# A change to a kernel

A Trainium2 kernel in raw Bass. Each change is traced through the code before it is run; then its result is given, and at the end why.

## The inputs

From the reference program:

~~~python
D_MODEL = 1024
BATCH = 1
SEQ = 256
DEPTH = 2
PLE_DIM = 256
D_FF = 2816
EPS = 1e-6
ROPE_THETA = 10000.0
RET_THETA = 10000.0
N_NORMS = 7
A_HEADS = 4
A_DK = 128
A_DV = 128
A_CHUNK = 64
B_Q_HEADS = 8
B_KV_HEADS = 2
B_HEAD_DIM = 64
B_WINDOW = 128
B_BLOCK = 128
C_HEADS = 4
C_DK = 256
C_DV = 512
C_CHUNK = 128
N_EVEN = (DEPTH + 1) // 2
N_ODD = DEPTH // 2
A_KW = A_HEADS * A_DK
A_VW = A_HEADS * A_DV
B_QW = B_Q_HEADS * B_HEAD_DIM
B_KW = B_KV_HEADS * B_HEAD_DIM
EVEN_SPLITS = [A_KW, 2 * A_KW, 2 * A_KW + A_VW, 2 * A_KW + 2 * A_VW, 2 * A_KW + 2 * A_VW + B_QW,
               2 * A_KW + 2 * A_VW + B_QW + B_KW]
EVEN_IN = 2 * A_KW + 2 * A_VW + B_QW + 2 * B_KW
EVEN_OUT = A_VW + B_QW
C_KW = C_HEADS * C_DK
C_VW = C_HEADS * C_DV
ODD_SPLITS = [C_KW, 2 * C_KW, 2 * C_KW + C_VW]
ODD_IN = 2 * C_KW + 2 * C_VW
ODD_OUT = C_VW
GRID_W = 64
CTX_LEN = 256
N_MIXERS = 3
POOL_WINDOWS = (2, 4, 8, 16)
POOL_GROUPS = 4
POOL_GW = D_MODEL // POOL_GROUPS
HEAD_DIM = 128
def setup_inputs(seed=0):
    out = dict(first_inputs(seed))
    for name, value in second_inputs(seed + 1).items():
        if name != "x":
            out[name + "_2"] = value
    return out
def setup_inputs(seed=0):
    import zlib
    import numpy as np
    out = dict(_drawn_inputs(seed))
    spreads = {}
    factors = {'hgrn_lb': 5.278,
     'ctx_2': 8.0,
     'ada_b_2': 2.848,
     'norm_g_2': 8.0,
     'pool_scale_2': 8.0,
     'attn_q_g_2': 8.0,
     'attn_k_g_2': 8.0,
     'final_g_2': 2.838}
    for name, (base, spread) in spreads.items():
        noise = np.random.default_rng([zlib.crc32(name.encode()), seed]).standard_normal(out[name].shape)
        drawn = base * np.exp(spread * noise) if base else spread * noise
        out[name] = __import__('jax').numpy.asarray(drawn.astype(out[name].dtype))
    for name, factor in factors.items():
        out[name] = (out[name] * factor).astype(out[name].dtype)
    return out
~~~

## The kernel

This version passes the check below. Parts that the changes do not touch are left out, as marked.

~~~python
from contextlib import ExitStack
import numpy as np
import concourse.bass as bass
from concourse import mybir
F32 = mybir.dt.float32
F32R = mybir.dt.float32r
I32 = mybir.dt.int32
ACT = mybir.ActivationFunctionType
ALU = mybir.AluOpType
AX_X = mybir.AxisListType.X
P = 128
D = 1024
KT = D // P
SEQ = 256
MT = SEQ // P
SLAB = 2048
NSLOT = 3
EPS = 1e-6
D_FF = 2816
FFN_STEPS = D_FF // 256
MLP_H = 4096
MLP_STEPS = MLP_H // 512
EVEN_IN = 2816
ODD_IN = 6144
ADA_W = 6 * D
ADA_T = ADA_W // P
N_NORMS = 7
C_IDENT, C_TRI, C_SUF, C_IND, C_SWA, C_INV, C_SEL, C_AX, C_END = np.cumsum(
# ... lines 29 to 64 left out
    def __init__(self):
        self.next, self.more = 0, 0
    def back(self, k):
        g = self.next - k
        return g % NSLOT, g // NSLOT + 1 + self.more
    def take(self):
        self.next += 1
        return self.back(1)
    def pairs(self, eng, n, body):
        with eng.Fori(0, n // 6) as t:
            self.more = 4 * t
            for u in range(6):
                body(6 * t + u, 4 + 2 * (u % 2))
        self.more = 0
        self.next += (n // 6 - 1) * 12
    def loop(self, eng, n, per, body):
        with eng.Fori(0, n // NSLOT) as t:
            self.more = per * t
            for u in range(NSLOT):
                body(NSLOT * t + u)
        self.more = 0
        self.next += (n // NSLOT - 1) * NSLOT * per
        for i in range(n - n % NSLOT, n):
            body(i)
def build(nc, T, out):
    with ExitStack() as ctx:
        def sb(name, shape, dt=F32):
            return ctx.enter_context(nc.sbuf_tensor(name, shape, dt))
        sems = {}
        def S(name):
            if name not in sems:
                sems[name] = ctx.enter_context(nc.semaphore(name))
            return sems[name]
# ... lines 98 to 127 left out
        ps = ctx.enter_context(nc.psum_tensor("ps", [P, 8, 512], F32))
        ident = const[:, C_IDENT:C_TRI]
        def acc(m):
            return ps[:, 2 * m:2 * m + 2, :].rearrange("p b n -> p (b n)")
        def bank(b):
            return ps[:, b, :]
        def region(a, *shape):
            n = int(np.prod(shape))
            names = "abcde"[:len(shape)]
            spec = f"p ({' '.join(names)}) -> p {' '.join(names)}"
            return arena[:, a:a + n].rearrange(spec, **dict(zip(names, shape)))
        def cut(ap, *shape):
            names = "abcde"[:len(shape)]
            spec = f"p ({' '.join(names)}) -> p {' '.join(names)}"
            return ap.rearrange(spec, **dict(zip(names, shape)))
        def over(ap, axis, n):
            v = ap.unsqueeze(axis)
            shape = list(v.shape)
            shape[axis] = n
            return v.to_broadcast(shape)
        def rows(w):
            return w.rearrange("(k p) n -> p k n", p=P)
        def dst(slot, k):
            return raw[:, slot, :].rearrange("p (k n) -> p k n", k=k)
        def halves(src, k):
            return [(src[:, i * k // 2:(i + 1) * k // 2, :],
                     lambda s, i=i: dst(s, k)[:, i * k // 2:(i + 1) * k // 2, :]) for i in range(2)]
        def ffn_up(l, which, half, j):
            w = T[f"ffn{which}_w_in"][l].rearrange("(k p) (u n) -> p k u n", p=P, u=2)
            return [(w[:, 4 * half:4 * half + 4, u, bass.ds(j * 256, 256)],
                     lambda s, u=u: raw[:, s, :].rearrange("p (k u n) -> p k u n", k=4, u=2)[:, :, u, :])
                    for u in range(2)]
        def wide(w, k0):
            return halves(rows(w)[:, bass.ds(k0, 2), :], 2)
        def block4(w, half, col):
            return halves(rows(w)[:, 4 * half:4 * half + 4, bass.ds(col, 512)], 4)
        def tall(w, col):
            return halves(rows(w)[:, :, bass.ds(col, 256)], 8)
        def ada_slab(run, i):
            return tall(T["ada_w_2"][run // 2], (run % 2) * 12 * 256 + i * 256)
# ... lines 168 to 181 left out
        PT = region(12032, 6, 512)
        r1 = region(12032, MT, 10, 32)
        r2 = region(12672, MT, 10, 32)
        LF = region(5632, MT, 512)
        EB = region(6656, MT, 512)
        ENB = region(7680, MT, 512)
        ED = region(8704, MT, 512)
# ... lines 189 to 216 left out
        PAD = 8
        A = region(6272, KT, SEQ + 2 * PAD)
        B = region(8448, KT, SEQ + 2 * PAD)
        C = region(10624, 6, SEQ + 2 * PAD)
# ... lines 221 to 223 left out
        YQK = region(4224, MT, 1536)
        YCK = region(7296, MT, 512)
        VL = region(0, MT, 512)
        VC = region(3200, MT, 512)
        xn_ctx_att = region(8320, MT, D)
        sq_l = region(10368, MT, 1536)
        sq_c = region(13440, MT, 512)
# ... lines 231 to 233 left out
        E = region(4224, 2, 4, 512)
        PT_a = region(8320, 2, 4, 4, P)
        OA = region(12416, MT, D)
        qk_g = cut(table[:, 0:256], 2, P)
# ... lines 238 to 242 left out
        ATT_SCALE = 128 ** -0.5
        def scale_of(l, j, v):
            return mod[:, l, j, v, :]
        def ada_of(l, part, v):
            return ada_t[:, l * ADA_T + part * KT:l * ADA_T + (part + 1) * KT, v]
        block = ctx.enter_context(nc.Block())
# ... lines 249 to 262 left out
            def load(what):
                slot, uses = ring.take()
                if not isinstance(uses, int) or uses > 1:
                    sp.wait_ge(S(f"lo{slot}"), 2 * (uses - 1))
                for src, view in what:
                    sp.dma_start(view(slot), src).then_inc(S(f"raw{slot}"), 16)
# ... lines 269 to 271 left out
                def step(i):
                    load(ffn_up(l, which, 0, i + 1))
                    load(ffn_up(l, which, 1, i + 1))
                    load(wide(wo, 2 * i))
                    load(ada_slab(run, i + 1))
# ... lines 277 to 282 left out
            def even():
                for kind, half, col in even_in:
                    w = T["even_w_in"][0]
                    load(block4(w, half, col) if kind == "b" else tall(w, col))
                for j in range(4):
                    load(wide(T["even_w_out"][0], 2 * j))
            def ple(l):
                load(wide(T["ple_w_proj"][l], 0))
                for j in range(4):
                    load(wide(T["ple_w_gate"][l], 2 * j))
            def odd():
                def chunk(c, _):
                    for half in range(2):
                        load(block4(T["odd_w_in"][0], half, c * 512))
                ring.pairs(sp, ODD_IN // 512, chunk)
                for j in range(8):
                    load(wide(T["odd_w_out"][0], 2 * j))
            def mlp(l):
                w1, w2 = T["mlp_w1_2"][l], T["mlp_w2_2"][l]
                def step(i):
                    load(block4(w1, 0, (i + 1) * 512))
                    load(block4(w1, 1, (i + 1) * 512))
                    load(wide(w2, 4 * i))
                    load(wide(w2, 4 * i + 2))
                load(block4(w1, 0, 0))
                load(block4(w1, 1, 0))
                ring.loop(sp, MLP_STEPS - 1, 4, step)
                load(wide(w2, 4 * MLP_STEPS - 4))
                load(wide(w2, 4 * MLP_STEPS - 2))
# ... lines 312 to 333 left out
        def _(pe):
            ring = Ring()
            n = {k: 0 for k in ("xt", "epi", "pj", "ada", "gain", "xn", "mlp")}
            def three(dst, a_hi, a_lo, slot, c0, width, start, stop):
                hi, lo = w_hi[:, slot, c0:c0 + width], w_lo[:, slot, c0:c0 + width]
                pe.matmul(dst, a_hi, hi, start=start, stop=False)
                pe.matmul(dst, a_hi, lo, start=False, stop=False)
                return pe.matmul(dst, a_lo, hi, start=False, stop=stop)
            def slab(slot, uses, half):
                pe.wait_ge(S(f"lo{slot}"), 2 * uses - 1 + half)
            def turn(dst, src, to=ident):
                k = src.shape[0]
                return pe.transpose(dst, src, to[0:k, 0:k])
            def xt_fill(src, order=(0, 1, 2, 3), of_h=False):
                for b in order:
                    if of_h and n["epi"] and b % 2 == 0:
                        pe.wait_ge(S("h_upd"), 4 * n["epi"] - 2 + b)
                    if b == 3 and n["ada"]:
                        pe.wait_ge(S("ada_cols"), n["ada"])
                    for k in range(2):
                        for m in range(MT):
                            c = (2 * b + k) * P
                            last = turn(ps[:, 4 + b, k * SEQ + m * P:k * SEQ + (m + 1) * P], src[:, m, c:c + P])
                    last.then_inc(S("xt_ps"), 1)
                    n["xt"] += 1
# ... lines 359 to 374 left out
            def add_rows(a_hi, a_lo, k0, first, final, out0=0, sig0="acc0"):
                slot, uses = ring.take()
                for k in range(2):
                    slab(slot, uses, k)
                    for m in range(MT):
                        for h in range(2):
                            last = three(bank(out0 + 2 * m + h), a_hi[:, k0 + k, m * P:(m + 1) * P],
                                         a_lo[:, k0 + k, m * P:(m + 1) * P], slot, k * 1024 + h * 512, 512,
                                         first and k == 0, final and k == 1)
                        if final and k == 1 and m == 0:
                            last.then_inc(S(sig0), 1)
                    last.then_inc(S(f"used{slot}"), 1)
            def acc_is_free():
                if n["epi"]:
                    pe.wait_ge(S("acc_free"), 4 * n["epi"])
            def clear(b0):
                for b in range(b0, b0 + 4):
                    pe.matmul(bank(b), zeros[:, 0:P], zeros[:, :], start=True, stop=False)
            def hidden(tag, j, tiles):
                pe.wait_ge(S(tag + "h1"), 2 * j + 2)
                for b in range(tiles // 2):
                    for k in range(2):
                        for m in range(MT):
                            c = (2 * b + k) * P
                            last = turn(ps[:, 6 + b, k * SEQ + m * P:k * SEQ + (m + 1) * P], h1[:, m, c:c + P])
                    last.then_inc(S(tag + "ht_ps"), 1)
            def ada_product(j):
                if not isinstance(j, int) or j > 0:
                    pe.wait_ge(S("ada_cols"), j)
                slot, uses = ring.take()
                for k in range(KT):
                    if k % 4 == 0:
                        slab(slot, uses, k // 4)
                    for w in (w_hi, w_lo):
                        last = pe.matmul(ps[:, 7, 0:256], s4[:, k, :], w[:, slot, k * 256:(k + 1) * 256],
                                         start=k == 0 and w is w_hi, stop=k == KT - 1 and w is w_lo)
                    if k % 4 == 3:
                        last.then_inc(S(f"used{slot}"), 1)
            def ada_turn(j):
                pe.wait_ge(S("ada_row"), j + 1)
                for t in range(2):
                    last = pe.matmul(ps[:, 7, 256 + 2 * t:258 + 2 * t], ada_rows[0:4, t * P:(t + 1) * P],
                                     const[0:4, C_SEL:C_AX], start=True, stop=True)
                last.then_inc(S("ada_ps"), 1)
# ... lines 419 to 428 left out
                def step(i):
                    hidden("f_", base + i, 2)
                    up(4, "f_up0")
                    ada_turn(ada + i)
                    pe.wait_ge(S("f_ht"), base + i + 1)
                    add_rows(ht_hi, ht_lo, 0, False, False)
                    ada_product(ada + i + 1)
# ... lines 436 to 444 left out
            def chunk(c, wait_xt=False):
                if c >= 2:
                    pe.wait_ge(S("pj_act"), n["pj"] + c - 1)
                    pe.wait_ge(S("pj_dve"), n["pj"] + c - 1)
                up(4 + 2 * (c % 2), "pj0", wait_xt)
            pe.wait_ge(S("const_in"), 16)
# ... lines 451 to 462 left out
            s_last, uses = ring.take()
            pe.wait_ge(S("pj_act"), 4)
            pe.wait_ge(S("pj_dve"), 4)
            for half in range(2):
                slab(s_last, uses, half)
# ... lines 468 to 488 left out
            pe.wait_ge(S("e_kT"), 1)
            pe.wait_ge(S("pj_act"), 6)
            pe.wait_ge(S("pj_dve"), 6)
            for o in range(2):
                q_rows = slice(64 * o, 64 * o + 64)
# ... lines 494 to 602 left out
            def odd_chunk(c, b):
                pe.wait_ge(S("pj_act"), c + n["pj"] - 1)
                pe.wait_ge(S("pj_dve"), c + n["pj"] - 1)
                up(b, "pj0")
            ring.pairs(pe, ODD_IN // 512, odd_chunk)
            n["pj"] += 12
            for m in range(MT):
                pe.wait_ge(S("o_rope"), 2 * (m + 1))
                pe.wait_ge(S("pj_act"), n["pj"])
                for b in range(4):
                    for j in range(4):
# ... lines 614 to 635 left out
            yo = Yo[:, :, 4096:6144]
            for part in range(2):
                pe.wait_ge(S("o_y"), 4 * (part + 1))
                if part == 0:
                    xt_fill(yo[:, :, 0:1024])
                    pe.wait_ge(S("o_y"), 8)
# ... lines 642 to 645 left out
                for j in range(4):
                    add_rows(xt_hi, xt_lo, 2 * j, False, part == 1 and j == 3)
            n["epi"] += 1
            ffn(3)
            ple(1)
            def wait_xn():
                n["xn"] += 1
                pe.wait_ge(S("xn_act"), n["xn"])
                pe.wait_ge(S("xn_dve"), n["xn"])
            def gain_row():
                acc_is_free()
                n["gain"] += 1
                pe.wait_ge(S("diag"), n["gain"])
                for b in range(2):
                    last = pe.matmul(bank(b), ones, diag[:, 4 * b:4 * b + 4].rearrange("p k c -> p (k c)"),
                                     start=True, stop=True)
                last.then_inc(S("gain_ps"), 1)
# ... lines 663 to 671 left out
                def down(i, final):
                    pe.wait_ge(S("m_ht"), base + i + 1)
                    add_rows(ht_hi, ht_lo, 0, False, False)
                    add_rows(ht_hi, ht_lo, 2, False, final)
                def step(i):
                    hidden("m_", base + i, 4)
                    up(4, "m_up0")
                    down(i, False)
# ... lines 680 to 703 left out
                n["epi"] += 1
            pe.wait_ge(S("p_t"), 8)
            mlp(xn_lat)
            mlp(xn_ctx)
            wait_xn()
            xt_fill(xn_lat, of_h=True)
            gain_row()
            for c in range(6):
                if c == 4:
                    pe.wait_ge(S("pj_act"), n["pj"] + 4)
                    pe.wait_ge(S("pj_dve"), n["pj"] + 4)
                    wait_xn()
                    xt_fill(xn_ctx_att)
                chunk(c, wait_xt=c in (0, 4))
            n["pj"] += 6
            pe.wait_ge(S("gain_set"), n["gain"])
            pe.wait_ge(S("a_rope"), 1)
            for b in range(4):
                for k in range(2):
                    for m in range(MT):
                        c = (2 * b + k) * P
                        last = turn(ps[:, b, k * SEQ + m * P:k * SEQ + (m + 1) * P], YQK[:, m, c:c + P])
                last.then_inc(S("a_q_ps"), 1)
            pe.wait_ge(S("pj_act"), n["pj"])
            pe.wait_ge(S("a_kc"), 1)
            for v, (src, c0) in enumerate(((YCK, 0), (YQK, 1024))):
                for g in range(4):
                    for m in range(MT):
                        c = c0 + g * P
                        at = (g % 2) * SEQ + m * P
                        last = turn(ps[:, 4 + 2 * v + g // 2, at:at + P], src[:, m, c:c + P])
                last.then_inc(S("a_k_ps"), 1)
            pe.wait_ge(S("a_qT"), 4)
            pe.wait_ge(S("a_kT"), 2)
            def scores(b):
                if b >= 2:
                    pe.wait_ge(S("a_oa"), b - 1)
                for j in range(4):
                    h = 4 * (b % 2) + j
                    q = qT_a[:, h, (b // 2) * P:(b // 2 + 1) * P]
                    for v in range(2):
                        last = pe.matmul(ps[:, h, v * SEQ:(v + 1) * SEQ], q, kT_a[:, v, h // 2, :],
                                         start=True, stop=True)
                last.then_inc(S("a_sc"), 1)
            def weigh(b):
                g0 = 4 * (b % 2)
                for j in range(4):
                    pe.wait_ge(S("a_e"), 4 * b + j + 1)
                    for k in range(4):
                        last = turn(ps[:, g0 + j, k * P:(k + 1) * P], E[:, b % 2, j, k * P:(k + 1) * P])
                    last.then_inc(S("a_pT"), 1)
                pe.wait_ge(S("a_PTa"), 2 * b + 2)
                pe.wait_ge(S("a_PTd"), 2 * b + 2)
                for j in range(4):
                    c = ((g0 + j) // 2) * P
                    for k in range(4):
                        val = (VC, VL)[k // 2][:, k % 2, c:c + P]
                        last = pe.matmul(ps[:, g0, j * P:(j + 1) * P], PT_a[:, b % 2, j, k, :], val,
                                         start=k == 0, stop=k == 3)
                last.then_inc(S("a_o"), 1)
            scores(0)
            scores(1)
            weigh(0)
            scores(2)
            weigh(1)
            scores(3)
            weigh(2)
            weigh(3)
            pe.wait_ge(S("a_oa"), 4)
            xt_fill(OA)
            clear(0)
            pe.wait_ge(S("xt_ready"), n["xt"])
            for j in range(4):
                add_rows(xt_hi, xt_lo, 2 * j, False, j == 3)
            n["epi"] += 1
            mlp(xn_lat)
        @block.scalar
        def _(act):
            ring = Ring()
            n = {k: 0 for k in ("xt", "sq", "epi", "pj", "gain", "mlp")}
            def split():
                slot, uses = ring.take()
                act.wait_ge(S(f"raw{slot}"), 32 * uses)
                for half in range(2):
                    if not isinstance(uses, int) or uses > 1:
                        act.wait_ge(S(f"used{slot}"), 2 * uses - 3 + half)
                    c = slice(half * 1024, half * 1024 + 1024)
                    act.activation(w_hi[:, slot, c], raw[:, slot, c], ACT.Copy).then_inc(S(f"hi{slot}"), 1)
            def xt_turn(scale=None, bias=None, order=(0, 1, 2, 3)):
                for b in order:
                    act.wait_ge(S("xt_ps"), n["xt"] + 1)
                    n["xt"] += 1
                    if scale is None:
                        last = act.activation(t_buf[:, 2 * b:2 * b + 2, :], cut(bank(4 + b), 2, SEQ), ACT.Copy)
                    else:
                        for k in range(2):
                            kt = 2 * b + k
                            last = act.activation(t_buf[:, kt, :], ps[:, 4 + b, k * SEQ:(k + 1) * SEQ], ACT.Identity,
                                                  bias=0.0 if bias is None else bias[:, kt:kt + 1],
                                                  scale=scale[:, kt:kt + 1])
                    last.then_inc(S("xt_t"), 1)
            def squares(src, scale=1.0):
                for m in range(MT):
                    if n["sq"] or m:
                        act.wait_ge(S("ssq"), 2 * n["sq"] + m)
                    act.activation(junk, src(m), ACT.Square, scale=scale,
                                   accum_out=ssq[:, n["sq"] % 4, m:m + 1]).then_inc(S("ssq"), 1)
                n["sq"] += 1
            def wait_used(k):
                slot, uses = ring.back(k)
                act.wait_ge(S(f"used{slot}"), 2 * uses)
            def acc_when_done(m):
                if m == 0:
                    act.wait_ge(S("acc0"), n["epi"] + 1)
                else:
                    wait_used(3)
                return acc(m)
            def gain_of(l, j):
                c = (l * N_NORMS + j) * KT
                return norm_t[:, c:c + KT]
            def ada_row():
                act.activation(ada_rows[:, :], ps[0:4, 7, 0:256], ACT.Copy).then_inc(S("ada_row"), 1)
# ... lines 826 to 835 left out
                def swish(j, k_back):
                    for m in range(MT):
                        if m == 0:
                            act.wait_ge(S("f_up0"), j + 1)
                        else:
                            wait_used(k_back)
                        act.activation(sg[:, m, 0:256], ps[:, 4 + m, 0:256], ACT.Silu,
                                       scale=rstd[:, k, m:m + 1]).then_inc(S("f_sg"), 1)
                def turned(j):
                    act.wait_ge(S("f_ht_ps"), j + 1)
                    act.activation(ht_hi[:, 0:2, :], cut(bank(6), 2, SEQ), ACT.Copy).then_inc(S("f_ht_hi"), 1)
                    wait_used(3)
                    ada_row()
# ... lines 849 to 852 left out
                def step(i):
                    turned(base + i)
                    split()
                    split()
                    swish(base + i + 1, 3)
                    split()
                    split()
# ... lines 860 to 878 left out
            for c in range(5):
                split()
                act.wait_ge(S("pj0"), n["pj"] + c + 1)
                act.activation(Ye[:, 0, c * 512:(c + 1) * 512], bank(4 + 2 * (c % 2)), ACT.Copy,
                               scale=rstd[:, k, 0:1]).then_inc(S("pj_act"), 1)
                split()
            act.wait_ge(S("pj0"), n["pj"] + 6)
            act.activation(Ye[:, 0, 2560:2816], ps[:, 6, 0:256], ACT.Copy,
                           scale=rstd[:, k, 0:1]).then_inc(S("pj_act"), 1)
            n["pj"] += 6
            split()
            act.wait_ge(S("pj_dve"), n["pj"])
            act.activation(Ye[:, :, 0:512], Ye[:, :, 0:512], ACT.Silu).then_inc(S("e_silu"), 1)
            act.activation(Ye[:, :, 1536:2048], Ye[:, :, 1536:2048], ACT.Silu).then_inc(S("e_silu"), 1)
# ... lines 893 to 919 left out
            act.wait_ge(S("e_o"), 1)
            act.activation(EB, ps[:, 2:4, :], ACT.Square).then_inc(S("e_osq"), 1)
            xt_turn(order=(0, 1))
            for _ in range(3):
# ... lines 924 to 938 left out
                def z_when_done(m):
                    act.wait_ge(S("z_ready"), 2 * l + m + 1)
                    return z_s[:, m, :]
# ... lines 942 to 951 left out
            def odd_chunk(c, b):
                split()
                act.wait_ge(S("pj0"), c + n["pj"] + 1)
                act.activation(Yo[:, 0, bass.ds(c * 512, 512)], bank(b), ACT.Copy,
                               scale=rstd[:, k, 0:1]).then_inc(S("pj_act"), 1)
                split()
            ring.pairs(act, ODD_IN // 512, odd_chunk)
            n["pj"] += 12
            act.wait_ge(S("pj_dve"), n["pj"])
            act.wait_ge(S("pj_act"), n["pj"])
            for m in range(MT):
                act.activation(Yo[:, m, 4096:6144], Yo[:, m, 4096:6144], ACT.Silu).then_inc(S("o_silu"), 1)
# ... lines 964 to 968 left out
            for h in range(4):
                for m in range(MT):
                    act.wait_ge(S("o_o"), 2 * h + m + 1)
                    i = 2 * h + m
                    if i >= 4:
                        act.wait_ge(S("o_ssq"), i - 3)
                    act.activation(cut(tmp[:], 4, 512)[:, i % 4], bank((4, 6, 0, 2)[h] + m), ACT.Square,
                                   accum_out=ssq_h[:, 8 + 2 * h + m:9 + 2 * h + m]).then_inc(S("o_ssq"), 1)
            act.wait_ge(S("o_ssq"), 8)
            for part in range(2):
                xt_turn()
                for _ in range(3 if part == 0 else 4):
                    split()
            squares(acc_when_done)
# ... lines 983 to 985 left out
            def norm(h, epilogues, xn):
                act.wait_ge(S("h_upd"), 4 * epilogues)
                k = n["sq"] % 4
                squares(lambda m: h[:, m, :])
                act.wait_ge(S("rstd"), n["sq"])
                act.activation(xn[:, 0, :], h[:, 0, :], ACT.Copy, scale=rstd[:, k, 0:1]).then_inc(S("xn_act"), 1)
            def gain_copy():
                n["gain"] += 1
                act.wait_ge(S("gain_ps"), n["gain"])
                act.activation(gain[:], acc(0), ACT.Copy).then_inc(S("gain_set"), 1)
# ... lines 996 to 1003 left out
                def turned(j):
                    act.wait_ge(S("m_ht_ps"), 2 * j + 2)
                    act.activation(ht_hi[:], cut(ps[:, 6:8, :].rearrange("p b n -> p (b n)"), 4, SEQ),
                                   ACT.Copy).then_inc(S("m_ht_hi"), 1)
                def relu(j, k_back):
                    for m in range(MT):
                        if m == 0:
                            act.wait_ge(S("m_up0"), j + 1)
                        else:
                            wait_used(k_back)
                        act.activation(relu_s[:, m, :], bank(4 + m), ACT.Relu).then_inc(S("m_relu"), 1)
                def step(i):
                    turned(base + i)
                    split()
                    split()
                    relu(base + i + 1, 3)
                    split()
                    split()
# ... lines 1022 to 1036 left out
                for b in range(4):
                    act.wait_ge(S("p_ps"), 4 * v + b + 1)
                    for k in range(2):
                        kt = 2 * b + k
                        last = act.activation(A[:, kt, PAD:PAD + SEQ], ps[:, 4 + b, k * SEQ:(k + 1) * SEQ],
                                              ACT.Identity, bias=ada_of(0, 0, v)[:, kt:kt + 1],
                                              scale=scale_of(0, 0, v)[:, kt:kt + 1])
                    last.then_inc(S("p_t"), 1)
                gain_copy()
                n["epi"] += 1
            norm(h_lat, 9, xn_lat)
            mlp(0, 0, ahead=(h_ctx, 10, xn_ctx))
            mlp(0, 1, ahead=(h_lat, 11, xn_lat))
            xt_turn(scale_of(1, 0, 0), ada_of(1, 0, 0))
            gain_copy()
            split()
            norm(h_ctx, 12, xn_ctx_att)
            to = [YQK[:, 0, 0:512], YQK[:, 0, 512:1024], YQK[:, 0, 1024:1536], VL[:, 0], YCK[:, 0], VC[:, 0]]
            for c in range(6):
                if c == 4:
                    xt_turn(scale_of(1, 0, 1), ada_of(1, 0, 1))
                    act.wait_ge(S("pj_dve"), n["pj"] + 4)
                    act.wait_ge(S("pj_act"), n["pj"] + 4)
                    act.activation(sq_l, YQK, ACT.Square).then_inc(S("a_sq"), 1)
                split()
                act.wait_ge(S("pj0"), n["pj"] + c + 1)
                act.activation(to[c], bank(4 + 2 * (c % 2)), ACT.Copy).then_inc(S("pj_act"), 1)
                split()
            act.wait_ge(S("pj_dve"), n["pj"] + 5)
            act.wait_ge(S("pj_act"), n["pj"] + 5)
            act.activation(sq_c[:, 0, :], YCK[:, 0, :], ACT.Square)
            act.activation(sq_c[:, 1, :], YCK[:, 1, :], ACT.Square).then_inc(S("a_sq"), 1)
            n["pj"] += 6
            for b in range(2):
                act.wait_ge(S("a_q_ps"), b + 1)
                act.activation(qT_a[:, 2 * b:2 * b + 2, :], cut(bank(b), 2, SEQ), ACT.Copy).then_inc(S("a_qT"), 1)
            act.wait_ge(S("a_k_ps"), 1)
            act.activation(kT_a[:, 0], cut(ps[:, 4:6, :].rearrange("p b n -> p (b n)"), 4, SEQ),
                           ACT.Copy).then_inc(S("a_kT"), 1)
            def exps(b):
                act.wait_ge(S("a_mx"), b + 1)
                for j in range(4):
                    c = 4 * b + j
                    act.activation(E[:, b % 2, j, :], bank(4 * (b % 2) + j), ACT.Exp, bias=anm[:, c:c + 1],
                                   scale=ATT_SCALE, accum_out=asm[:, c:c + 1]).then_inc(S("a_e"), 1)
            def turned_weights(b):
                for j in (0, 2):
                    act.wait_ge(S("a_pT"), 4 * b + j + 1)
                    act.activation(PT_a[:, b % 2, j], cut(bank(4 * (b % 2) + j), 4, P),
                                   ACT.Copy).then_inc(S("a_PTa"), 1)
            exps(0)
            exps(1)
            turned_weights(0)
            exps(2)
            turned_weights(1)
            exps(3)
            turned_weights(2)
            turned_weights(3)
            xt_turn()
            for _ in range(3):
                split()
            n["epi"] += 1
            norm(h_lat, 13, xn_lat)
            mlp(1, 0, last=True)
            act.wait_ge(S("h_upd"), 4 * 14)
            squares(lambda m: h_lat[:, m, :])
        @block.vector
        def _(dve):
            ring = Ring()
            n = {k: 0 for k in ("xt", "sq", "epi", "pj", "ple", "step", "gain", "mlp")}
            TT = dve.tensor_tensor
            def step(ins):
                n["step"] += 1
                ins.then_inc(S("dve_step"), 1)
                dve.wait_ge(S("dve_step"), n["step"])
            def split():
                slot, uses = ring.take()
                for half in range(2):
                    c = slice(half * 1024, half * 1024 + 1024)
                    dve.wait_ge(S(f"hi{slot}"), 2 * uses - 1 + half)
                    TT(w_lo[:, slot, c], raw[:, slot, c], w_hi[:, slot, c].bitcast(F32),
                       ALU.subtract).then_inc(S(f"lo{slot}"), 1)
            def xt_split(order=(0, 1, 2, 3)):
                for b in order:
                    dve.wait_ge(S("xt_t"), n["xt"] + 1)
                    n["xt"] += 1
                    kk = slice(2 * b, 2 * b + 2)
                    step(dve.tensor_copy(xt_hi[:, kk, :], t_buf[:, kk, :]))
                    TT(xt_lo[:, kk, :], t_buf[:, kk, :], xt_hi[:, kk, :].bitcast(F32),
                       ALU.subtract).then_inc(S("xt_ready"), 1)
            def epilogue(src, scaled=True, target=None):
# ... lines 1128 to 1132 left out
                for half in range(2):
                    c = slice(512 * half, 512 * half + 512)
                    for m in range(MT):
                        ins = dve.scalar_tensor_tensor(cut(tmp[:], 2, MT, 512)[:, half, m], src(m)[:, c], rstd[:, k, m:m + 1],
# ... lines 1137 to 1149 left out
            def ada_cols(at):
                dst = ada_t[:, bass.ds(at, 2), :] if not isinstance(at, int) else ada_t[:, at:at + 2, :]
                dve.tensor_copy(dst, cut(ps[:, 7, 256:260], 2, 2)).then_inc(S("ada_cols"), 1)
# ... lines 1153 to 1162 left out
                def gated(j):
                    for m in range(MT):
                        dve.wait_ge(S("f_sg"), 2 * j + m + 1)
                        dve.scalar_tensor_tensor(h1[:, m, 0:256], ps[:, 4 + m, 256:512], rstd[:, k, m:m + 1],
                                                 sg[:, m, 0:256], ALU.mult, ALU.mult).then_inc(S("f_h1"), 1)
                def ht_low(j):
                    dve.wait_ge(S("f_ht_hi"), j + 1)
                    TT(ht_lo[:, 0:2, :], cut(bank(6), 2, SEQ), ht_hi[:, 0:2, :].bitcast(F32),
                       ALU.subtract).then_inc(S("f_ht"), 1)
                def step(i):
                    ht_low(base + i)
                    split()
                    dve.wait_ge(S("ada_ps"), ada + i + 1)
                    ada_cols(2 * ada + 2 * i)
                    split()
                    gated(base + i + 1)
                    split()
                    split()
# ... lines 1181 to 1207 left out
            for c in range(5):
# ... lines 1209 to 1213 left out
                dve.tensor_scalar(Ye[:, 1, c * 512:(c + 1) * 512], bank(5 + 2 * (c % 2)), rstd[:, k, 1:2], None,
                                  ALU.mult).then_inc(S("pj_dve"), 1)
                split()
            slot, uses = ring.back(3)
            dve.wait_ge(S(f"used{slot}"), 2 * uses)
            dve.tensor_scalar(Ye[:, 1, 2560:2816], ps[:, 7, 0:256], rstd[:, k, 1:2], None,
                              ALU.mult).then_inc(S("pj_dve"), 1)
            n["pj"] += 6
            split()
            dve.wait_ge(S("pj_act"), n["pj"])
            dve.wait_ge(S("pj_dve"), n["pj"])
            dve.wait_ge(S("rope_set"), 2)
            qk = Ye[:, :, 2048:2688].rearrange("p m (h x d) -> p m h x d", h=10, x=2)
            x1, x2 = qk[:, :, :, 0, :], qk[:, :, :, 1, :]
            cos, sin = over(rope_cos[:, :, 0:32], 2, 10), over(rope_sin[:, :, 0:32], 2, 10)
            TT(rot[:, :, :, 0, :], x1, cos, ALU.mult)
            TT(r1, x2, sin, ALU.mult)
# ... lines 1231 to 1239 left out
            step(TT(top, lb_in[:, 0], lb_in[:, 1], ALU.max))
            TT(lb_in, lb_in, over(top, 1, 2), ALU.subtract).then_inc(S("e_lb_in"), 1)
            dve.wait_ge(S("e_qk_ps"), 3)
            dve.tensor_copy(kT, cut(bank(2), 2, SEQ)).then_inc(S("e_kT"), 1)
# ... lines 1244 to 1343 left out
            def odd_chunk(c, b):
                split()
                slot, uses = ring.back(3)
                dve.wait_ge(S(f"used{slot}"), 2 * uses)
                dve.tensor_scalar(Yo[:, 1, bass.ds(c * 512, 512)], bank(b + 1), rstd[:, k, 1:2], None,
                                  ALU.mult).then_inc(S("pj_dve"), 1)
                split()
            ring.pairs(dve, ODD_IN // 512, odd_chunk)
            n["pj"] += 12
            dve.wait_ge(S("pj_act"), n["pj"])
            dve.wait_ge(S("pj_dve"), n["pj"])
            t1, t2 = ropet[:, 0], ropet[:, 1]
            for m in range(MT):
# ... lines 1357 to 1404 left out
            def xn_tile1(h, epilogues, xn):
                dve.wait_ge(S("h_upd"), 4 * epilogues)
                k = n["sq"] % 4
                n["sq"] += 1
                dve.wait_ge(S("rstd"), n["sq"])
                dve.tensor_scalar(xn[:, 1, :], h[:, 1, :], rstd[:, k, 1:2], None, ALU.mult).then_inc(S("xn_dve"), 1)
            def gain_diag(g):
                if n["gain"]:
                    dve.wait_ge(S("gain_ps"), n["gain"])
                else:
                    dve.wait_ge(S("ones_set"), 1)
                n["gain"] += 1
                TT(diag, over(ident, 1, KT), g.unsqueeze(2).to_broadcast([P, KT, P]), ALU.mult).then_inc(S("diag"), 1)
            def last_slab(k):
                slot, uses = ring.back(k)
                return f"used{slot}", 2 * uses
            def gated_add(h, gains, done):
                dve.wait_ge(S("gain_set"), gains)
                dve.wait_ge(S("acc0"), n["epi"] + 1)
                for half in range(2):
                    c = slice(512 * half, 512 * half + 512)
                    for m in range(MT):
                        if half == 0 and m == 1:
# ... lines 1428 to 1442 left out
                def squared_relu(j):
                    for m in range(MT):
                        dve.wait_ge(S("m_relu"), 2 * j + m + 1)
                        TT(h1[:, m, :], bank(4 + m), relu_s[:, m, :], ALU.mult).then_inc(S("m_h1"), 1)
                def ht_low(j):
                    dve.wait_ge(S("m_ht_hi"), j + 1)
                    TT(ht_lo[:], cut(ps[:, 6:8, :].rearrange("p b n -> p (b n)"), 4, SEQ), ht_hi[:].bitcast(F32),
                       ALU.subtract).then_inc(S("m_ht"), 1)
                def step(i):
                    ht_low(base + i)
                    split()
                    split()
                    squared_relu(base + i + 1)
                    split()
                    split()
# ... lines 1458 to 1470 left out
            def pool_sums(v):
                dve.wait_ge(S("p_t"), 4 * (v + 1))
                w = SEQ + 2 * PAD
                step(TT(B[:, :, 1:w], A[:, :, 0:w - 1], A[:, :, 1:w], ALU.add))
                step(TT(C[:, :, 2:w - 1], B[:, 2:8, 1:w - 2], B[:, 2:8, 3:w], ALU.add))
                step(TT(B[:, 4:8, 4:w - 3], C[:, 2:6, 2:w - 5], C[:, 2:6, 6:w - 1], ALU.add))
                step(TT(C[:, 4:6, 8:w - 8], B[:, 6:8, 4:w - 12], B[:, 6:8, 12:w - 4], ALU.add))
                out_v = pooled[v]
                for g, sums in enumerate((B[:, 0:2], C[:, 0:2], B[:, 4:6], C[:, 4:6])):
                    last = TT(out_v[:, 2 * g:2 * g + 2, :], sums[:, :, PAD:PAD + SEQ], over(inv_cnt[:, g], 1, 2), ALU.mult)
                step(last)
                TT(out_v, out_v, A[:, :, PAD:PAD + SEQ], ALU.subtract).then_inc(S("pooled"), 1)
# ... lines 1483 to 1493 left out
            xn_tile1(h_ctx, 12, xn_ctx_att)
            to = [YQK[:, 1, 0:512], YQK[:, 1, 512:1024], YQK[:, 1, 1024:1536], VL[:, 1], YCK[:, 1], VC[:, 1]]
            def head_norm(y, sq, nsq, cols, heads):
                dve.wait_ge(S("a_sq"), nsq)
                dve.tensor_reduce(ssq_h[:, cols], cut_heads(sq), AX_X, ALU.add).then_inc(S("ssq_h"), 1)
                dve.wait_ge(S("rstd_h"), 5 + nsq)
                yh = cut_heads(y)
                step(TT(yh, yh, rstd_h[:, cols].unsqueeze(2).to_broadcast([P, heads, P]), ALU.mult))
            def cut_heads(y):
                return y.rearrange("p m (h d) -> p (m h) d", d=P)
            def norm_lat():
                dve.wait_ge(S("qk_g_in"), 32)
                head_norm(YQK, sq_l, 1, slice(8, 32), 24)
                qs = YQK[:, :, 0:1024].rearrange("p m (h d) -> p m h d", d=P)
                ks = YQK[:, :, 1024:1536].rearrange("p m (h d) -> p m h d", d=P)
                for m in range(MT):
                    TT(qs[:, m], qs[:, m], over(qk_g[:, 0], 1, 8), ALU.mult)
                    last = TT(ks[:, m], ks[:, m], over(qk_g[:, 1], 1, 4), ALU.mult)
                step(last)
            def rope_lat():
                for m in range(MT):
                    x = YQK[:, m].rearrange("p (h s x d) -> p h s x d", h=12, s=2, x=2)
                    x1, x2 = x[:, :, :, 0, :], x[:, :, :, 1, :]
                    tab = cut(const[:, C_AX + m * P:C_AX + (m + 1) * P], 2, 2, 32)
                    cos, sin = over(tab[:, 0], 1, 12), over(tab[:, 1], 1, 12)
                    TT(rope_t[:, 0], x2, sin, ALU.mult)
                    step(TT(rope_t[:, 1], x1, sin, ALU.mult))
                    TT(x1, x1, cos, ALU.mult)
                    step(TT(x2, x2, cos, ALU.mult))
                    TT(x1, x1, rope_t[:, 0], ALU.subtract)
                    last = TT(x2, x2, rope_t[:, 1], ALU.add)
                    if m == 0:
                        step(last)
                last.then_inc(S("a_rope"), 1)
            for c in range(6):
                if c == 4:
                    xt_split()
                    norm_lat()
                if c == 5:
                    rope_lat()
                split()
                slot, uses = ring.back(3)
                dve.wait_ge(S(f"used{slot}"), 2 * uses)
                dve.tensor_copy(to[c], bank(5 + 2 * (c % 2))).then_inc(S("pj_dve"), 1)
                split()
            n["pj"] += 6
            dve.wait_ge(S("a_rope"), 1)
            head_norm(YCK, sq_c, 2, slice(0, 8), 8)
            kc8 = cut_heads(YCK)
            TT(kc8, kc8, over(qk_g[:, 1], 1, 8), ALU.mult).then_inc(S("a_kc"), 1)
            for b in range(2, 4):
                dve.wait_ge(S("a_q_ps"), b + 1)
                dve.tensor_copy(qT_a[:, 2 * b:2 * b + 2, :], cut(bank(b), 2, SEQ)).then_inc(S("a_qT"), 1)
            dve.wait_ge(S("a_k_ps"), 2)
            dve.tensor_copy(kT_a[:, 1], cut(ps[:, 6:8, :].rearrange("p b n -> p (b n)"), 4, SEQ)).then_inc(S("a_kT"), 1)
            def maxima(b):
                c = slice(4 * b, 4 * b + 4)
                dve.wait_ge(S("a_sc"), b + 1)
                g0 = 4 * (b % 2)
                step(dve.tensor_reduce(amx[:, c], ps[:, g0:g0 + 4, :], AX_X, ALU.max))
                dve.tensor_scalar(anm[:, c], amx[:, c], -ATT_SCALE, None, ALU.mult).then_inc(S("a_mx"), 1)
            def turned_weights(b):
                for j in (1, 3):
                    dve.wait_ge(S("a_pT"), 4 * b + j + 1)
                    dve.tensor_copy(PT_a[:, b % 2, j], cut(bank(4 * (b % 2) + j), 4, P)).then_inc(S("a_PTd"), 1)
            def normed_out(b):
                c = slice(4 * b, 4 * b + 4)
                dve.wait_ge(S("a_e"), 4 * b + 4)
                step(dve.reciprocal(ard[:, c], asm[:, c]))
                dve.wait_ge(S("a_o"), b + 1)
                TT(cut(OA[:, b // 2, (b % 2) * 512:(b % 2) * 512 + 512], 4, P), cut(bank(4 * (b % 2)), 4, P),
                   ard[:, c].unsqueeze(2).to_broadcast([P, 4, P]), ALU.mult).then_inc(S("a_oa"), 1)
            maxima(0)
            maxima(1)
            turned_weights(0)
            normed_out(0)
            maxima(2)
            turned_weights(1)
            normed_out(1)
            maxima(3)
            turned_weights(2)
            normed_out(2)
            turned_weights(3)
            normed_out(3)
            xt_split()
            for _ in range(3):
                split()
            gated_add(h_lat, n["gain"], last_slab(3))
            xn_tile1(h_lat, 13, xn_lat)
            mlp(1, 0, h_lat, last=True)
            k = n["sq"] % 4
            n["sq"] += 1
            dve.wait_ge(S("final_g_in"), 16)
            dve.wait_ge(S("rstd"), n["sq"])
            for m in range(MT):
                dve.scalar_tensor_tensor(out_t[:, m], h_lat[:, m], rstd[:, k, m:m + 1], final_g, ALU.mult,
                                         ALU.mult).then_inc(S("out_ready"), 1)
        @block.gpsimd
        def _(pool):
            n = {k: 0 for k in ("sq", "epi", "step")}
            def step(ins):
                n["step"] += 1
                ins.then_inc(S("pool_step"), 1)
                pool.wait_ge(S("pool_step"), n["step"])
            def token_scale(factor=1.0):
                k = n["sq"] % 4
                n["sq"] += 1
                pool.wait_ge(S("ssq"), 2 * n["sq"])
                step(pool.tensor_scalar(rstd[:, k, :], ssq[:, k, :], 1.0 / (D * factor ** 2), EPS / factor ** 2,
                                        ALU.mult, ALU.add))
                pool.tensor_tensor(rstd[:, k, :], rstd[:, k, :], minus_half[:, 0:MT],
                                   ALU.pow).then_inc(S("rstd"), 1)
            def head_scale(cols, width):
                step(pool.tensor_scalar(rstd_h[:, cols], ssq_h[:, cols], 1.0 / width, EPS, ALU.mult, ALU.add))
                pool.tensor_tensor(rstd_h[:, cols], rstd_h[:, cols], minus_half[:, cols],
                                   ALU.pow).then_inc(S("rstd_h"), 1)
            def load_gain(l, j):
                if n["epi"]:
                    pool.wait_ge(S("h_upd"), 4 * n["epi"])
                n["epi"] += 1
                pool.dma_start(gain[:], T["norm_g"][l, j].partition_broadcast(P)).then_inc(S("gain_in"), 16)
# ... lines 1615 to 1627 left out
            turns = region(8200, MT, 160)
            part = region(8600, MT, 160)
            step(pool.tensor_copy(posf, pos_i[:]))
            ang = rope_sin
# ... lines 1632 to 1635 left out
            for quarter, dst in ((0.25, rope_cos), (0.0, rope_sin)):
# ... lines 1637 to 1639 left out
                for j, c in enumerate(two_pi):
                    step(pool.tensor_scalar(part, turns, c, None, ALU.mult))
                    step(pool.tensor_tensor(dst[:], ang[:] if j == 0 else dst[:], part, ALU.subtract))
                if quarter:
                    step(pool.tensor_scalar(dst[:], dst[:], 1.5707963267948966, None, ALU.add))
                step(pool.tensor_scalar(dst[:], dst[:], 3.1415925, -3.1415925, ALU.min, ALU.max))
            pool.tensor_copy(posf, posf).then_inc(S("rope_ang"), 1)
            def after_ffn(l, j, factor=0.5):
                token_scale(factor)
                load_gain(l, j)
            after_ffn(0, 3)
            token_scale()
            pool.wait_ge(S("ssq_h"), 1)
            head_scale(slice(0, 8), 128)
            token_scale()
            pool.dma_start(p_in, T["p"][0, 0].rearrange("(m p) d -> p m d", p=P)).then_inc(S("p_in"), 16)
# ... lines 1656 to 1666 left out
            for h in range(4):
                pool.wait_ge(S("o_ssq"), 2 * (h + 1))
                head_scale(slice(8 + 2 * h, 10 + 2 * h), 512)
            token_scale()
            pool.dma_start(p_in, T["p"][1, 0].rearrange("(m p) d -> p m d", p=P)).then_inc(S("p_in"), 16)
# ... lines 1672 to 1683 left out
            pool.wait_ge(S("pooled"), 2)
            pool.dma_start(qk_g[:, 0], T["attn_q_g_2"][0].partition_broadcast(P)).then_inc(S("qk_g_in"), 16)
            pool.dma_start(qk_g[:, 1], T["attn_k_g_2"][0].partition_broadcast(P)).then_inc(S("qk_g_in"), 16)
            for _ in range(2):
                token_scale()
            pool.wait_ge(S("ssq_h"), 2)
            head_scale(slice(8, 32), 128)
            pool.wait_ge(S("ssq_h"), 3)
            head_scale(slice(0, 8), 128)
            pool.wait_ge(S("a_kc"), 1)
            pool.dma_start(final_g, T["final_g_2"].partition_broadcast(P)).then_inc(S("final_g_in"), 16)
            token_scale()
            token_scale()
INPUTS = ("x", "p", "positions", "norm_g", "ffn1_w_in", "ffn1_w_out", "ffn2_w_in", "ffn2_w_out", "ple_w_proj",
# ... lines 1698 to 1700 left out
def kernel(**inputs):
# ... lines 1702 to 1706 left out
    arrays.update(const_tab=const_tab, decay_tab=decay_tab, pool_tab=pool_tab)
    args = {name: nc.dram_tensor(name + "_dram", a.shape, mybir.dt.from_np(a.dtype), kind="ExternalInput").ap()
            for name, a in arrays.items()}
    out = nc.dram_tensor("out_dram", (1, SEQ, D), F32, kind="ExternalOutput").ap()
# ... lines 1711 to 1714 left out
~~~

## The check

Each version is built for the chip and then run in the instruction-level simulator with its race detector on. The run must end, and the outputs must be finite and agree with the reference within bounds. A version can fail by a data race, a semaphore race, a deadlock, NaN or inf, wrong values, a read of memory that it has not written, or a refusal by the build. The simulator fills memory that was never written with NaN and refuses most reads of bytes that still belong to an earlier tile.

## Change 1, to the kernel above

~~~diff
--- before.py
+++ after.py
@@ -725,6 +725,7 @@
                         last = turn(ps[:, b, k * SEQ + m * P:k * SEQ + (m + 1) * P], YQK[:, m, c:c + P])
                 last.then_inc(S("a_q_ps"), 1)
             pe.wait_ge(S("pj_act"), n["pj"])
+            pe.wait_ge(S("pj_dve"), n["pj"])
             pe.wait_ge(S("a_kc"), 1)
             for v, (src, c0) in enumerate(((YCK, 0), (YQK, 1024))):
                 for g in range(4):
@@ -745,13 +746,15 @@
                         last = pe.matmul(ps[:, h, v * SEQ:(v + 1) * SEQ], q, kT_a[:, v, h // 2, :],
                                          start=True, stop=True)
                 last.then_inc(S("a_sc"), 1)
-            def weigh(b):
+            def turn_weights(b):
                 g0 = 4 * (b % 2)
                 for j in range(4):
                     pe.wait_ge(S("a_e"), 4 * b + j + 1)
                     for k in range(4):
                         last = turn(ps[:, g0 + j, k * P:(k + 1) * P], E[:, b % 2, j, k * P:(k + 1) * P])
                     last.then_inc(S("a_pT"), 1)
+            def weigh(b):
+                g0 = 4 * (b % 2)
                 pe.wait_ge(S("a_PTa"), 2 * b + 2)
                 pe.wait_ge(S("a_PTd"), 2 * b + 2)
                 for j in range(4):
@@ -761,14 +764,10 @@
                         last = pe.matmul(ps[:, g0, j * P:(j + 1) * P], PT_a[:, b % 2, j, k, :], val,
                                          start=k == 0, stop=k == 3)
                 last.then_inc(S("a_o"), 1)
-            scores(0)
-            scores(1)
-            weigh(0)
-            scores(2)
-            weigh(1)
-            scores(3)
-            weigh(2)
-            weigh(3)
+            for b in (0, 2):
+                for part in (scores, turn_weights, weigh):
+                    part(b)
+                    part(b + 1)
             pe.wait_ge(S("a_oa"), 4)
             xt_fill(OA)
             clear(0)
@@ -1058,14 +1057,14 @@
                     act.wait_ge(S("pj_dve"), n["pj"] + 4)
                     act.wait_ge(S("pj_act"), n["pj"] + 4)
                     act.activation(sq_l, YQK, ACT.Square).then_inc(S("a_sq"), 1)
+                if c == 5:
+                    act.wait_ge(S("pj_dve"), n["pj"] + 5)
+                    act.wait_ge(S("pj_act"), n["pj"] + 5)
+                    act.activation(sq_c, YCK, ACT.Square).then_inc(S("a_sq"), 1)
                 split()
                 act.wait_ge(S("pj0"), n["pj"] + c + 1)
                 act.activation(to[c], bank(4 + 2 * (c % 2)), ACT.Copy).then_inc(S("pj_act"), 1)
                 split()
-            act.wait_ge(S("pj_dve"), n["pj"] + 5)
-            act.wait_ge(S("pj_act"), n["pj"] + 5)
-            act.activation(sq_c[:, 0, :], YCK[:, 0, :], ACT.Square)
-            act.activation(sq_c[:, 1, :], YCK[:, 1, :], ACT.Square).then_inc(S("a_sq"), 1)
             n["pj"] += 6
             for b in range(2):
                 act.wait_ge(S("a_q_ps"), b + 1)
@@ -1084,14 +1083,10 @@
                     act.wait_ge(S("a_pT"), 4 * b + j + 1)
                     act.activation(PT_a[:, b % 2, j], cut(bank(4 * (b % 2) + j), 4, P),
                                    ACT.Copy).then_inc(S("a_PTa"), 1)
-            exps(0)
-            exps(1)
-            turned_weights(0)
-            exps(2)
-            turned_weights(1)
-            exps(3)
-            turned_weights(2)
-            turned_weights(3)
+            for b in (0, 2):
+                for part in (exps, turned_weights):
+                    part(b)
+                    part(b + 1)
             xt_turn()
             for _ in range(3):
                 split()
@@ -1530,6 +1525,9 @@
                     xt_split()
                     norm_lat()
                 if c == 5:
+                    head_norm(YCK, sq_c, 2, slice(0, 8), 8)
+                    kc8 = cut_heads(YCK)
+                    TT(kc8, kc8, over(qk_g[:, 1], 1, 8), ALU.mult).then_inc(S("a_kc"), 1)
                     rope_lat()
                 split()
                 slot, uses = ring.back(3)
@@ -1537,10 +1535,6 @@
                 dve.tensor_copy(to[c], bank(5 + 2 * (c % 2))).then_inc(S("pj_dve"), 1)
                 split()
             n["pj"] += 6
-            dve.wait_ge(S("a_rope"), 1)
-            head_norm(YCK, sq_c, 2, slice(0, 8), 8)
-            kc8 = cut_heads(YCK)
-            TT(kc8, kc8, over(qk_g[:, 1], 1, 8), ALU.mult).then_inc(S("a_kc"), 1)
             for b in range(2, 4):
                 dve.wait_ge(S("a_q_ps"), b + 1)
                 dve.tensor_copy(qT_a[:, 2 * b:2 * b + 2, :], cut(bank(b), 2, SEQ)).then_inc(S("a_qT"), 1)
@@ -1563,18 +1557,10 @@
                 dve.wait_ge(S("a_o"), b + 1)
                 TT(cut(OA[:, b // 2, (b % 2) * 512:(b % 2) * 512 + 512], 4, P), cut(bank(4 * (b % 2)), 4, P),
                    ard[:, c].unsqueeze(2).to_broadcast([P, 4, P]), ALU.mult).then_inc(S("a_oa"), 1)
-            maxima(0)
-            maxima(1)
-            turned_weights(0)
-            normed_out(0)
-            maxima(2)
-            turned_weights(1)
-            normed_out(1)
-            maxima(3)
-            turned_weights(2)
-            normed_out(2)
-            turned_weights(3)
-            normed_out(3)
+            for b in (0, 2):
+                for part in (maxima, turned_weights, normed_out):
+                    part(b)
+                    part(b + 1)
             xt_split()
             for _ in range(3):
                 split()
~~~

### Trace

1. Hunks in order.
 - PE adds a `pj_dve` wait before the key turns (banks 4 to 7).
 - PE splits `weigh` into `turn_weights` and `weigh`, touching `E`, `PT_a`, `a_pT`, `a_PTa`, `a_PTd`, `a_o`.
 - PE runs scores, turns, weigh for pairs (0,1), then (2,3).
 - ACT moves the `sq_c` square to the top of c=5 as one instruction.
 - ACT reorders `exps` and `turned_weights` by pairs.
 - DVE moves `head_norm(YCK…)` and the `a_kc` multiply before `rope_lat` at c=5, and drops the `a_rope` wait.
 - DVE reorders `maxima`, `turned_weights`, `normed_out` by pairs.

2. Key turns on PE. Does the earlier `a_kc` lose an ordering? Formerly it followed the DVE copy of c=5, so it implied that bank 7 had been read and `VC[:, 1]` written. Now it precedes that copy. The key turns write banks 4+2v+g//2, that is 4 to 7, and `weigh` later reads `VC`. The added `pe.wait_ge(S("pj_dve"), n["pj"])` comes after `n["pj"] += 6`, so it needs all six DVE copies, the last reading bank 5+2*(5%2)=7. The line before gives the ACT side, bank 6. Both orders are restored.

3. ACT at c=5. `to[4]` is `YCK[:, 0]` on ACT and `YCK[:, 1]` on DVE. The square waits for `pj_dve` and `pj_act` at n+5, so c=4 is complete on both. Neither half is read early. `sq_c` is region 13440 to 14464, next to `sq_l` at 10368 to 13440 and clear of `YCK` at 7296 to 8320. The shapes [P,2,512] match, in SBUF.

4. Could writing `sq_c` earlier meet another user of those bytes? `rope_t` has an address in left-out lines. In the old order the square was gated by `pj_dve` n+5, which arrives before `rope_lat`, so the two could already overlap in time. Now DVE waits for `a_sq` 2 and reduces `sq_c` before rope begins. That pair is ordered more tightly than before. `xn_ctx_att` ends at 10368. The PE chunks read the xt buffers, and pool buffer `C` ends at 12256. Nothing printed claims 13440 upward at that time.

5. Can the c=5 waits form a cycle? For DVE's copy, `ring.back(3)` names slab 2c+1 after the split takes slab 2c+3. At c=4 the second split takes slab 12 on both engines. Chunk 4 on PE needs slabs 8 and 9, plus the xt pieces ACT and DVE finish at the top of c=4. It posts `pj0` and the used counts. ACT copies and DVE copies, giving n+5 on both counters. ACT splits slab 12, squares, and posts `a_sq`=2. DVE has only its own slab 12 split before its wait. Slab 12 reuses the slot of slab 9, released by chunk 4. Nothing in this chain needs chunk 5 first.

6. Pool's part: `head_norm` with nsq=2 increments `ssq_h` to 3 and waits for `rstd_h` at 7. Pool's sequence waits for `ssq_h` 2, scales columns 8 to 32, waits for 3, then scales 0 to 8, giving 6 and 7. The latitude head norm still comes first, at c=4, so the counts retain their meaning. Before them Pool needs only the `pooled` 2 wait and the ssq pairs, the last of them already used to build `xn_ctx_att`. No cycle forms.

7. DVE same-engine hazards. `yh` is written in place under `step`, which waits for completion, and then `kc8` multiplies it. The next instruction is rope's `TT(rope_t[:, 0], x2, sin)`, reading `YQK`, which norm_lat finished under `step(last)` in c=4. It neither reads nor writes `YCK`. The Trainium skill on VectorE warns that same-engine read-after-write is unsafe without a semaphore; no such pair is new here. The removed `a_rope` wait protected the following `YCK` work only from rope, whose printed operands are `YQK`, `const` and `rope_t`. PE still waits for `a_rope` before the query turns, and those precede the k turns of `YQK`.

8. Does Pool's final gain DMA now land too early? It follows `a_kc`, now before rope. `qk_g` is `table[:, 0:256]`; its readers are norm_lat (stepped) and the `kc8` multiply, which itself carries the increment. Rope reads angles from `const`. The places of `final_g` and `rope_t` are in left-out lines, so whether they share bytes cannot be seen and no fault can be drawn from it.

9. Pair schedule, first pair. PE: scores(0) banks 0 to 3 (`a_sc` 1), scores(1) banks 4 to 7 (2). DVE maxima 0 and 1 post `a_mx` 1 and 2; ACT exps post `a_e` 1 to 8. turn_weights(0) writes bank j only after `a_e` j+1, when max and exp have read it; turn_weights(1) does the same in bank 4+j with 5 to 8. ACT then copies banks 0,2 and 4,6, and DVE banks 1,3 and 5,7. weigh(0) waits for 2 and 2, weigh(1) for 4 and 4, each meaning both copies for that block. They write banks 0 and 4. DVE meanwhile waits for `a_o` 1, then 2, reading banks 0 and 4. Different engines never share a bank unordered.

10. Second pair. scores(2) waits for `a_oa` 1 before banks 0 to 3; scores(3) for 2 before banks 4 to 7. The other banks' copies were covered by the weigh waits. exps(2) overwrites `E[:, 0]` after `a_mx` 3, hence after `a_sc` 3; the skill's TensorE page says matmuls complete in program order, so turns of block 0 are finished. `PT_a[:, 0]` is rewritten after `a_pT` 9 or more, behind weigh(0). The final block needs `a_e` 16, `a_pT` 16, PTa/PTd 8, `a_o` 4 and `a_oa` 4, all produced. xt_fill follows `a_oa` 4.

11. Deadlock across the three orders? PE issues both turns before weigh(0), matching ACT and DVE copying both blocks before `normed_out(0)`. Both normed outputs precede maxima(2), and the scores it needs wait only for those outputs. The order is acyclic.

12. Arena overlaps: `E` 4224 to 8320 covers `YQK` and `YCK`, but exps(0) follows scores, after every turn. `PT_a` 8320 to 12416 covers part of consumed `sq_l`. `OA` 12416 to 14464 covers `sq_c`, reduced long before on DVE and written before that on ACT.

13. Weighing: no certain fault appears. The riskiest new access is the PE key turn into bank 7 and later `VC` read after an early `a_kc`, closed by `pe.wait_ge(S("pj_dve"), n["pj"])`. Residual doubt is the unseen placement of `final_g` against rope. The forecast is a pass.

Verdict before the run: it passes the check (chance of passing: 88 in 100).

### Result

The version passed the check.

## Why change 1 passed

A near version failed with a data race:

~~~text
PsumBankConflict: PSUM bank conflict (core 0): PE WRITE(ps) and the earlier DVE READ(ps) both use PSUM bank 7, partitions 0-31, and nothing orders them: the earlier instruction is DVE instruction #1273 and engine PE is only synchronized with DVE instructions through #1270.
Prior Instruction I-13615 : DVE TensorCopy wait:S[used0]>=210 out=[dt.float32@arena_set+3712:[[15360, 128], [1, 512]]] in=[dt.float32@ps_set+3584:[[4096, 128], [1, 512]]]  update:S[pj_dve]++1
[cut]
~~~

From that version to this one:

~~~diff
--- before.py
+++ after.py
@@ -726,4 +726,5 @@
                 last.then_inc(S("a_q_ps"), 1)
             pe.wait_ge(S("pj_act"), n["pj"])
+            pe.wait_ge(S("pj_dve"), n["pj"])
             pe.wait_ge(S("a_kc"), 1)
             for v, (src, c0) in enumerate(((YCK, 0), (YQK, 1024))):
~~~

The change moves the multiply that posts `a_kc` from after the DVE loop to the top of `c == 5`, ahead of that trip's `dve.tensor_copy(to[c], bank(5 + 2 * (c % 2)))`. At c=5 the copy reads bank 7 and writes `VC[:, 1]`. Before the change, `a_kc` came later in DVE order than the copy, so `pe.wait_ge(S("a_kc"), 1)` ordered PE behind it. Now neither `a_kc` nor `a_rope` does. The key turns with v=1 and g=2, 3 write bank 7.

`pe.wait_ge(S("pj_dve"), n["pj"])`, placed after `n["pj"] += 6`, asks for the sixth DVE copy and restores the order.

The near version differs by that line alone. Its message names a DVE TensorCopy from `ps_set+3584` (7 x 512, bank 7) to `arena_set+3712` (3200 + 512, `VC[:, 1]`) that updates `pj_dve`. This is instruction #1273, and PE is synchronized only through #1270. The message does not print PE's instruction; the turn into bank 7 is the likely one.

The deciding rule is in the message and in the Trainium skill's PSUM page: two engines on one bank and quadrant need an order. The page says such a collision raises an error on the chip and mostly corrupts reads. On a chip, neither version was run.

The trace in hindsight. The forecast was right. Step 2 decided it: it saw that the early `a_kc` no longer covers the c=5 copy out of bank 7, and closed this with the added `pj_dve` wait. The near run confirms that. The later `VC` read, which step 13 also hangs on that line, has a second guard: `pe.wait_ge(S("a_qT"), 4)` needs DVE's two query copies, which follow the c=5 copy. Step 5's slab numbers rest partly on the left-out body of `mlp`, and steps 4 and 8 left the places of `rope_t` and `final_g` open. The simulator pass settles these for the checker only.

To carry over. When an instruction that posts a semaphore moves earlier on its engine, list the instructions it used to follow and, for each waiting engine whose later work conflicts with them in bytes or PSUM bank, find something else that orders it behind them, above all behind the last read of a PSUM bank that engine writes next.
